# A change to a kernel

A Trainium2 kernel in Tile for eight cores. Each change is traced through the code before it is run; then its result is given, and at the end why.

## The inputs

From the reference program:

~~~python
D_MODEL = 2048
BATCH = 1
SEQ = 256
DEPTH = 1
MLSTM_HEADS = 4
MLSTM_QK_DIM = 256
MLSTM_V_DIM = 512
MLSTM_QK_WIDTH = MLSTM_HEADS * MLSTM_QK_DIM
MLSTM_WIDTH = MLSTM_HEADS * MLSTM_V_DIM
CHUNK = 64
N_GATE_COLS = 4 * MLSTM_HEADS
LRU_WIDTH = D_MODEL
LRU_BLOCKS = 16
LRU_BLOCK_DIM = LRU_WIDTH // LRU_BLOCKS
LRU_C = 8.0
CONV_W = 4
CONV_LEFT = 2
N_DIR = 2
NORM_EPS = 1e-6
N_IN = 2 * MLSTM_QK_WIDTH + 3 * MLSTM_WIDTH + N_GATE_COLS + 2 * LRU_WIDTH + 2 * D_MODEL
kernel_name = "hybrid_mlstm_rglru_gated_parallel_encoder"
_drawn_inputs = setup_float32
def setup_float32(seed: int = 0) -> dict:
    key = jax.random.key(0)
    ks = jax.random.split(key, 16)
    f32 = jnp.float32
    nrm = lambda k, shape, scale: jax.random.normal(k, shape, f32) * scale
    x = jax.random.normal(ks[0], (BATCH, SEQ, D_MODEL), f32)
    norm_g = 1.0 + nrm(ks[1], (DEPTH, D_MODEL), 0.02)
    w_in = nrm(ks[2], (DEPTH, D_MODEL, N_IN), D_MODEL ** -0.5)
    i_bias = nrm(ks[3], (DEPTH, 2 * MLSTM_HEADS), 0.1)
    f_bias = 3.0 + 3.0 * jax.random.uniform(ks[4], (DEPTH, 2 * MLSTM_HEADS), f32)
    b_if = jnp.concatenate([i_bias, f_bias], axis=-1)
    head_g = 1.0 + nrm(ks[5], (DEPTH, MLSTM_WIDTH), 0.02)
    conv_w = nrm(ks[6], (DEPTH, CONV_W, LRU_WIDTH), CONV_W ** -0.5)
    conv_b = nrm(ks[7], (DEPTH, LRU_WIDTH), 0.02)
    w_rg = nrm(ks[8], (DEPTH, N_DIR, 2, LRU_BLOCKS, LRU_BLOCK_DIM, LRU_BLOCK_DIM), LRU_BLOCK_DIM ** -0.5)
    b_rg = nrm(ks[9], (DEPTH, N_DIR, 2, LRU_WIDTH), 0.02)
    u = jax.random.uniform(ks[10], (DEPTH, N_DIR, LRU_WIDTH), f32, 0.9, 0.999)
    lru_lambda = jnp.log(u) - jnp.log1p(-u)
    w_branch_a = nrm(ks[11], (DEPTH, MLSTM_WIDTH, D_MODEL), MLSTM_WIDTH ** -0.5)
    w_branch_b = nrm(ks[12], (DEPTH, LRU_WIDTH, D_MODEL), LRU_WIDTH ** -0.5)
    w_out = nrm(ks[13], (DEPTH, D_MODEL, D_MODEL), D_MODEL ** -0.5)
    final_g = 1.0 + nrm(ks[14], (D_MODEL,), 0.02)
    return {"x": x, "norm_g": norm_g, "w_in": w_in, "b_if": b_if, "head_g": head_g,
            "conv_w": conv_w, "conv_b": conv_b, "w_rg": w_rg, "b_rg": b_rg,
            "lru_lambda": lru_lambda, "w_branch_a": w_branch_a, "w_branch_b": w_branch_b,
            "w_out": w_out, "final_g": final_g}
def setup_float32(seed=0):
    import zlib
    import numpy as np
    out = dict(_drawn_inputs(seed))
    spreads = {}
    factors = {'norm_g': 4.261, 'head_g': 8.0, 'b_rg': 8.0, 'final_g': 2.783}
    for name, (base, spread) in spreads.items():
        noise = np.random.default_rng([zlib.crc32(name.encode()), seed]).standard_normal(out[name].shape)
        drawn = base * np.exp(spread * noise) if base else spread * noise
        out[name] = __import__('jax').numpy.asarray(drawn.astype(out[name].dtype))
    for name, factor in factors.items():
        out[name] = (out[name] * factor).astype(out[name].dtype)
    return out
def setup_inputs():
    return {k: jnp.asarray(v).astype(jnp.bfloat16) for k, v in setup_float32(0).items()}
~~~

## The kernel

This version passes the check below. Lines that stand in the diff are not repeated here, as marked.

~~~python
import concourse.bass as bass
from concourse import mybir
from concourse.kernels.custom_comms.operand import DstId, remote_transfer
from concourse.libnrt import (
    PhysicalAddress,
    get_dma_mask_from_physical,
    logical_to_physical_core_id,
)
GROUPS = [list(range(8))]
RANK = ("core_a", "core_b", "hbm")
BF = mybir.dt.bfloat16
F32 = mybir.dt.float32
F32R = mybir.dt.float32r
ALU = mybir.AluOpType
ACT = mybir.ActivationFunctionType
P = 128
EPS = 1e-6
NEG = -1e30
DEPTH = 3
def input_shard_spec():
    return {
        "head_g": (None, RANK),
        "conv_w": (None, None, RANK),
        "conv_b": (None, RANK),
        "w_rg": (None, None, None, RANK, None, None),
        "b_rg": (None, None, None, RANK),
        "lru_lambda": (None, None, RANK),
        "w_branch_a": (None, None, RANK),
        "w_branch_b": (None, None, RANK),
        "w_out": (None, None, RANK),
        "final_g": (RANK,),
    }
def _phys(arm):
    return [
        logical_to_physical_core_id(q, arm.node_id_4 & 1, trn_type="TRN2")
        for q in range(128)
    ]
def _to(arm, rank, mask, sem, src, dst):
    lg = arm.logical % 128
    pd = _phys(arm)[lg - lg % 8 + rank]
    reach = get_dma_mask_from_physical(arm.pa.phys, pd)
    mask = mask & reach
    assert mask, (lg, rank)
    pa = PhysicalAddress.from_phys(pd)
    return remote_transfer(
        dst_ids=[DstId(rid=pa.rid, pnc=pa.pnc)],
        dma_engine_mask=mask,
        remote_sem=sem.sem,
        src=src,
        dst=dst,
    )
def kernel(tc, ins, outs):
    nc = tc.nc
    out = outs[0]
    POOL = mybir.EngineType.Pool
    with (
        tc.sbuf_pool(name="sb", bufs=1) as sb,
        tc.sbuf_pool(name="wp", bufs=1) as wp,
        tc.psum_pool(name="pj", bufs=3) as pj,
        tc.psum_pool(name="tp", bufs=2) as tp,
        tc.psum_pool(name="ms", bufs=3) as ms,
    ):
        def T(shape, dt, name):
            return sb.tile(shape, dt, name=name)
        qk = T([P, 2, 2, 256], F32R, "qk")
# ... lines 66 to 94 stand in the diff
    nc.scalar.dma_start(out=ng[:], in_=ins["norm_g"][0].rearrange("(k p) -> k p", p=P))
# ... lines 96 to 129 stand in the diff
    ones_b = T([P, P], BF, "ones_b")
    up = T([P, P], BF, "up")
# ... lines 132 to 138 stand in the diff
    G.dma_start(out=vr[12:20], in_=ins["b_rg"][0].rearrange("d g (b p) -> (d g b) p", p=P))
    G.dma_start(out=vr[0:2], in_=r2(ins["head_g"][0]))
    bif = T([P, 16], BF, "bif")
# ... lines 142 to 156 stand in the diff
    PE.transpose(gp[:], ng[:], idb[:16, :16])
    gcol = T([P, 16], F32, "gcol")
# ... lines 159 to 194 stand in the diff
    G.memset(mkF[:], 0.0)
    G.memset(mkB[:], 0.0)
    G.affine_select(out=mkF[:, P:], in_=zf[:], pattern=[[-1, P]], compare_op=ALU.is_ge,
# ... lines 198 to 250 stand in the diff
            self.w, self.rhs = w, rhs
        def mm(self, c, k0=0, k1=16):
# ... lines 253 to 287 stand in the diff
    for b in range(2):
        S.activation(acc[0][:, b], xpad[:, b, 0:256], ACT.Identity, scale=cw(0, b),
                     bias=vec[:, 10 + b:11 + b])
    for b in range(2):
        V.scalar_tensor_tensor(out=acc[1][:, b], in0=xpad[:, b, 1:257], scalar=cw(1, b),
                               in1=acc[0][:, b], op0=ALU.mult, op1=ALU.add)
    for b in range(2):
        V.scalar_tensor_tensor(out=acc[0][:, b], in0=xpad[:, b, 2:258], scalar=cw(2, b),
                               in1=acc[1][:, b], op0=ALU.mult, op1=ALU.add)
# ... lines 297 to 304 stand in the diff
    def L(shape, dt, name):
        return lb.tile(shape, dt, name=name)
    for arm in tc.SwitchCoreId([POOL], n=256):
        r = arm.logical % 8
        cc.remote_dma_fused([
            _to(arm, r, 0x00FF, sems[0], mqk[:], qk[:, r & 1]),
# ... lines 311 to 328 stand in the diff
        return e
    def tanh_half(e, name):
        t_ = L([P, 2, 256], BF, name)
        S.activation(t_[:], e[:], ACT.Tanh, scale=0.5)
# ... lines 333 to 341 stand in the diff
    nm = T([P, 4], F32, "nm")
    den = T([P, 4], F32, "den")
    blocks = [
        (0, 0, 0, slice(0, P), mkF[:, P:]),
        (1, 0, 1, slice(0, 256), mkF[:]),
        (2, 1, 0, slice(0, 256), mkB[:]),
        (3, 1, 1, slice(P, 256), mkB[:, :P]),
    ]
    for i, d, j, r, mk in blocks:
        V.tensor_tensor(out=am[:, i, r], in0=ap_[:, d, r], in1=mk, op=ALU.add)
    for i, d, j, r, mk in blocks:
        V.tensor_reduce(out=mrow[:, i:i + 1], in_=am[:, i, r], axis=AX.X, op=ALU.max)
    V.tensor_scalar(mrow[:], mrow[:], 0.0, None, op0=ALU.max)
    V.tensor_scalar(nm[:], mrow[:], -1.0, None, op0=ALU.mult)
    bd = bc[:].rearrange("p t d -> p d t")
    em = T([P, 4], F32, "em")
    V.tensor_tensor(out=em[:].rearrange("p (d t) -> p d t", d=2),
                    in0=bd, in1=mrow[:].rearrange("p (d t) -> p d t", d=2), op=ALU.subtract)
# ... lines 360 to 375 stand in the diff
    V.scalar_tensor_tensor(out=nm[:], in0=den[:], scalar=-1.0, in1=den[:], op0=ALU.mult, op1=ALU.max)
    V.tensor_tensor(out=nm[:], in0=nm[:], in1=em[:], op=ALU.max)
    rd = T([P, 4], F32, "rd")
    V.reciprocal(rd[:], nm[:])
    pm = L([P, 2, 256], BF, "pm")
    V.tensor_scalar(pm[:, 0, :], gm[:, 2, :], rd[:, 2:3], None, op0=ALU.mult)
    V.tensor_scalar(pm[:, 1, :], gm[:, 1, :], rd[:, 1:2], None, op0=ALU.mult)
    V.scalar_tensor_tensor(out=pm[:, 0, :P], in0=gm[:, 0, :P], scalar=rd[:, 0:1], in1=pm[:, 0, :P],
# ... lines 384 to 411 stand in the diff
    hp = ms.tile([P, 2, 256], F32, name="m")
    for c in range(2):
        for s in range(2):
            PE.matmul(hp[:, c, :], lhsT=vb[s][:, c * P:(c + 1) * P], rhs=pT[:, s, :],
                      start=(s == 0), stop=(s == 1))
    hsq = L([P, 2, 256], BF, "hsq")
    S.activation(hsq[:], hp[:], ACT.Square)
    hv = L([P, 2, 256], F32, "hv")
    V.tensor_copy(hv[:], hp[:])
    pz = Proj(wz)
    pz.mm(0)
    sp2 = ms.tile([P, 2], F32, name="m")
    for j in range(2):
        for c in range(2):
# ... lines 426 to 432 stand in the diff
    cc.wait_inc(sems[1], 16, acquire=[ssr[:]])
# ... lines 434 to 439 stand in the diff
            if d == 0:
                V.tensor_tensor_scan(out=hl[:, 0, sl], data0=a[:, 0, sl], data1=u[:, 0, sl], initial=0.0,
                                     op0=ALU.mult, op1=ALU.add)
            else:
                V.tensor_tensor_scan(out=hl[:, 1, sl][:, ::-1], data0=a[:, 1, sl][:, ::-1],
                                     data1=u[:, 1, sl][:, ::-1], initial=0.0, op0=ALU.mult, op1=ALU.add)
    hb = T([P, 512], F32, "hb")
# ... lines 447 to 465 stand in the diff
    tz = tanh_half(z, "tz")
    goz = L([P, 512], BF, "goz")
    gz = L([P, 512], F32, "gz")
    V.scalar_tensor_tensor(out=gz[:], in0=fl(tz), scalar=1.0, in1=fl(z), op0=ALU.add, op1=ALU.mult)
    V.scalar_tensor_tensor(out=gz[:], in0=fl(to), scalar=1.0, in1=gz[:], op0=ALU.add, op1=ALU.mult)
    hs = L([P, 2, 256], F32, "hs")
    ya = L([P, 512], BF, "ya")
    for c in range(2):
# ... lines 474 to 483 stand in the diff
    ga = evac(pga.ps, "ga")
# ... lines 485 to 538 stand in the diff
~~~

## The check

Each version is built for the chip and then run in the instruction-level simulator with its race detector on. The run must end, and the outputs must be finite and agree with the reference within bounds. A version can fail by a data race, a semaphore race, a deadlock, NaN or inf, wrong values, a read of memory that it has not written, or a refusal by the build. The simulator fills memory that was never written with NaN and refuses most reads of bytes that still belong to an earlier tile. Tile gives a tile its slot at its first write; tiles of one tag take their slots in the order in which the code first writes them, while other ready work may be reordered; a deadlock over slots is found when the kernel is built.

## Change 1, to the kernel above

~~~diff
--- before.py
+++ after.py
@@ -66,29 +66,32 @@
         ssr = T([P, 2], F32, "ssr")
         Ya = T([P, 8, 512], BF, "Ya")
         Yb = T([P, 8, 512], BF, "Yb")
-        Mg = [T([P, 8, 256], BF, f"Mg{c}") for c in range(2)]
-        Rt = [T([P, 8, 258], BF, f"Rt{t}") for t in range(2)]
+        Mg = [T([P, 8, 2, P], BF, "Mg0"), T([P, 8, P], BF, "Mg1"), T([P, 8, P], BF, "Mg2")]
+        Rt = [T([P, 8, 256], BF, "Rt0"), T([P, 8, P], BF, "Rt1"), T([P, 8, P], BF, "Rt2")]
+        Rs = [T([P, 8, 4], BF, f"Rs{t}") for t in range(2)]
         with tc.collective(
             replica_groups=GROUPS,
-            shared_outs=[qk[:], ssr[:], Ya[:], Yb[:], Mg[0][:], Mg[1][:], Rt[0][:], Rt[1][:]],
-            sems=8,
+            shared_outs=[t[:] for t in [qk, ssr, Ya, Yb] + Mg + Rt + Rs],
+            sems=12,
         ) as cc, tc.manual_schedule():
-            _body(tc, nc, ins, out, cc, T, wp, pj, tp, ms, qk, ssr, Ya, Yb, Mg, Rt, POOL)
-def _body(tc, nc, ins, out, cc, T, wp, pj, tp, ms, qk, ssr, Ya, Yb, Mg, Rt, POOL):
+            _body(tc, nc, ins, out, cc, T, wp, pj, tp, ms, qk, ssr, Ya, Yb, Mg, Rt, Rs, POOL)
+def _body(tc, nc, ins, out, cc, T, wp, pj, tp, ms, qk, ssr, Ya, Yb, Mg, Rt, Rs, POOL):
     early = tc.sbuf_pool(name="early", bufs=1)
     eb = early.__enter__()
     def E(shape, dt, name):
         return eb.tile(shape, dt, name=name)
     V, S, G, PE = nc.vector, nc.scalar, nc.gpsimd, nc.tensor
     AX = mybir.AxisListType
-    pid = nc.sync.partition_id()
-    pidv = nc.vector.partition_id()
     sems = cc.sems
     x = ins["x"][0].rearrange("(t p) d -> p t d", p=P)
     win = ins["w_in"][0].rearrange("(k p) n -> p k n", p=P)
-    xt = [E([P, 2, 1024], BF, f"x{h}") for h in range(2)]
-    for h in range(2):
-        nc.sync.dma_start(out=xt[h][:], in_=x[:, :, h * 1024:(h + 1) * 1024])
+    xt = E([P, 2, 2048], BF, "xt")
+    def xload(c):
+        nc.sync.dma_start(out=xt[:, :, c * 512:(c + 1) * 512], in_=x[:, :, c * 512:(c + 1) * 512])
+    for c in range(3):
+        xload(c)
+    pid = nc.sync.partition_id()
+    pidv = nc.vector.partition_id()
     ng = E([16, P], BF, "ng")
     vr = T([24, P], BF, "vr")
     r2 = lambda ap: ap.rearrange("(b p) -> b p", p=P)
@@ -96,34 +99,38 @@
     nc.scalar.dma_start(out=vr[20:24], in_=ins["lru_lambda"][0].rearrange("d (b p) -> (d b) p", p=P))
     nc.scalar.dma_start(out=vr[2:10], in_=ins["conv_w"][0].rearrange("t (b p) -> (t b) p", p=P))
     loads = []
-    def load(dst, src):
+    def load(dst, src, after=None):
         i = nc.sync.dma_start(out=dst, in_=src)
-        if len(loads) >= DEPTH:
+        for dep in ([loads[-DEPTH]] if len(loads) >= DEPTH else []) + ([after] if after else []):
             tc.add_manual_dep(
-                i.ins, loads[-DEPTH].ins.name,
+                i.ins, dep.ins.name,
                 mybir.DependencyInfo(mybir.DependencyClass.Sync, mybir.DependencyReason.DATA),
-                reason="bounded number of loads in flight")
+                reason="bounded number of loads in flight, behind exchanges that are due")
         loads.append(i)
         return i
     wsl = [wp.tile([P, 16, 272 if i == 0 else 256], BF, name=f"w{i}") for i in range(6)]
-    def wload(slot, view):
-        for h in range(2):
-            load(wsl[slot][:, h * 8:h * 8 + 8, 0:256], view[:, h * 8:h * 8 + 8])
+    def whalf(slot, view, h, after=None):
+        load(wsl[slot][:, h * 8:h * 8 + 8, 0:256], view[:, h * 8:h * 8 + 8], after)
+    def wload(slot, view, after=None):
+        whalf(slot, view, 0, after)
+        whalf(slot, view, 1)
         return wsl[slot]
     def cols(base):
         return win[:, :, bass.ds(pid * 256 + base, 256)]
     def rows(name):
         return ins[name][0].rearrange("(k p) n -> p k n", p=P)
+    wxb = wsl[1]
+    whalf(1, cols(8208), 0)
+    xload(3)
+    whalf(1, cols(8208), 1)
     load(wsl[0][:, :, 256:272], win[:, :, 8192:8208])
     wv = wload(0, cols(2048))
-    wxb = wload(1, cols(8208))
     wqk = wload(2, win[:, :, bass.ds((pid % 2) * 1024 + (pid // 2) * 256, 256)])
     wrg = T([P, 2, 2, 2, P], BF, "wrg")
     for d in range(2):
         load(wrg[:, d], ins["w_rg"][0, d].rearrange("g b c e -> c g b e"))
     wzb = wload(3, cols(10256))
     wo = wload(4, cols(4096))
-    wz = wload(5, cols(6144))
     idb = T([P, P], BF, "idb")
     idf = T([P, P], F32, "idf")
     zf = T([P, P], F32, "zf")
@@ -132,7 +139,13 @@
     lo = T([P, P], BF, "lo")
     mkF = T([P, 256], F32, "mkF")
     mkB = T([P, 256], F32, "mkB")
+    quart = T([P, 1], F32, "quart")
+    mhalf = T([P, 2], F32, "mhalf")
+    warm = T([P, 1], F32, "warm")
     G.memset(ones_b[:], 1.0)
+    G.memset(quart[:], 0.25 + 2.0 ** -25)
+    G.memset(mhalf[:], -0.5)
+    S.activation(warm[:], quart[:], ACT.Softplus)
     G.affine_select(out=idb[:], in_=ones_b[:], pattern=[[-1, P]], compare_op=ALU.is_equal,
                     fill=0.0, base=0, channel_multiplier=1)
     G.dma_start(out=vr[10:12], in_=r2(ins["conv_b"][0]))
@@ -142,15 +155,13 @@
     G.dma_start(out=bif[:], in_=ins["b_if"][0].partition_broadcast(P))
     fg = T([P, 256], BF, "fg")
     G.dma_start(out=fg[:], in_=ins["final_g"][:].partition_broadcast(P))
-    mhalf = T([P, 2], F32, "mhalf")
-    G.memset(mhalf[:], -0.5)
     G.tensor_copy(idf[:], idb[:])
+    id2 = T([P, P], BF, "id2")
+    G.tensor_tensor(out=id2[:], in0=idb[:], in1=idb[:], op=ALU.add)
     G.affine_select(out=up[:], in_=ones_b[:], pattern=[[1, P]], compare_op=ALU.is_ge,
                     fill=0.0, base=0, channel_multiplier=-1)
     G.affine_select(out=lo[:], in_=ones_b[:], pattern=[[-1, P]], compare_op=ALU.is_ge,
                     fill=0.0, base=0, channel_multiplier=1)
-    quart = T([P, 1], F32, "quart")
-    G.memset(quart[:], 0.25 + 2.0 ** -25)
     xpad = T([P, 2, 260], F32, "xpad")
     G.memset(xpad[:], 0.0)
     gp = ms.tile([P, 16], BF, name="m")
@@ -159,36 +170,50 @@
     V.tensor_copy(gcol[:], gp[:])
     hT = T([P, 16, 256], BF, "hT")
     hR = E([P, 16, 256], F32R, "hR")
-    sq = T([P, 4], F32, "sq")
+    sq = T([P, 2, 2], F32, "sq")
     junk = [E([P, 1024], BF, f"junk{i}") for i in range(2)]
-    pts = []
-    def sumsq(h):
-        S.activation(junk[0][:], xt[h][:, 0, :], ACT.Square, accum_out=sq[:, h:h + 1])
-        V.scalar_tensor_tensor(out=junk[1][:], in0=xt[h][:, 1, :], scalar=1.0, in1=xt[h][:, 1, :],
-                               op0=ALU.mult, op1=ALU.mult, accum_out=sq[:, 2 + h:3 + h])
+    pts = [tp.tile([P, 4, 256], BF, name="t") if i < 2 else ms.tile([P, 4, 256], BF, name="m") for i in range(4)]
+    def transposes(k4):
+        for kk in range(4):
+            c = (k4 * 4 + kk) * P
+            for t in range(2):
+                PE.transpose(pts[k4][:, kk, t * P:(t + 1) * P], xt[:, t, c:c + P], idb[:])
     def evacs(dst, k4):
         for kk in range(4):
             k = k4 * 4 + kk
-            if k % 2:
+            if k4 % 2:
                 S.activation(dst[:, k, :], pts[k4][:, kk, :], ACT.Copy, scale=gcol[:, k:k + 1])
             else:
                 V.tensor_scalar(dst[:, k, :], pts[k4][:, kk, :], gcol[:, k:k + 1], None, op0=ALU.mult)
-    for k4 in range(4):
-        pt = tp.tile([P, 4, 256], BF, name="t") if k4 < 2 else ms.tile([P, 4, 256], BF, name="m")
-        pts.append(pt)
-        for kk in range(4):
-            k = k4 * 4 + kk
-            for t in range(2):
-                c = (k % 8) * P
-                PE.transpose(pt[:, kk, t * P:(t + 1) * P], xt[k // 8][:, t, c:c + P], idb[:])
-    for k4 in range(4):
-        evacs(hT, k4)
+    def sumsq(h):
+        S.activation(junk[0][:], xt[:, 0, h * 1024:(h + 1) * 1024], ACT.Square, accum_out=sq[:, h, 0:1])
+        xv = xt[:, 1, h * 1024:(h + 1) * 1024]
+        V.scalar_tensor_tensor(out=junk[1][:], in0=xv, scalar=1.0, in1=xv,
+                               op0=ALU.mult, op1=ALU.mult, accum_out=sq[:, h, 1:2])
+    transposes(0)
+    transposes(1)
+    transposes(2)
+    pxb = [pj.tile([P, 256], F32, name="p") for _ in range(2)]
+    def xbmm(c, k0, k1):
+        for k in range(k0, k1):
+            PE.matmul(pxb[c][:], lhsT=wxb[:, k, c * P:(c + 1) * P], rhs=hT[:, k, :],
+                      start=(k == 0), stop=(k == 15))
+    evacs(hT, 0)
+    evacs(hT, 1)
     sumsq(0)
+    xbmm(0, 0, 8)
+    transposes(3)
+    xbmm(1, 0, 8)
+    evacs(hT, 2)
+    evacs(hT, 3)
+    xbmm(0, 8, 16)
+    xbmm(1, 8, 16)
     sumsq(1)
     rst = T([P, 2], F32, "rst")
-    sqv = sq[:].rearrange("p (t h) -> p t h", h=2)
-    V.tensor_tensor(out=rst[:], in0=sqv[:, :, 0], in1=sqv[:, :, 1], op=ALU.add)
+    V.tensor_tensor(out=rst[:], in0=sq[:, 0], in1=sq[:, 1], op=ALU.add)
     V.tensor_scalar(rst[:], rst[:], 1.0 / 2048, EPS, op0=ALU.mult, op1=ALU.add)
+    evacs(hR, 0)
+    evacs(hR, 1)
     rstd = T([P, 2], F32, "rstd")
     G.tensor_tensor(out=rstd[:], in0=rst[:], in1=mhalf[:], op=ALU.pow)
     G.memset(zf[:], 0.0)
@@ -198,53 +223,6 @@
                     fill=NEG, base=0, channel_multiplier=1)
     G.affine_select(out=mkB[:, :P], in_=zf[:], pattern=[[1, P]], compare_op=ALU.is_ge,
                     fill=NEG, base=0, channel_multiplier=-1)
-    vg = [pj.tile([P, 272], F32, name="p") for _ in range(2)]
-    for kh in range(2):
-        for t in range(2):
-            for k in range(kh * 8, kh * 8 + 8):
-                PE.matmul(vg[t][:], lhsT=hT[:, k, t * P:(t + 1) * P], rhs=wv[:, k, :],
-                          start=(k == 0), stop=(k == 15))
-    vp = ms.tile([P, 24], BF, name="m")
-    PE.transpose(vp[:], vr[:], idb[:24, :24])
-    rp = ms.tile([P, 256], F32, name="m")
-    vec = T([P, 24], F32, "vec")
-    V.tensor_copy(vec[:], vp[:])
-    lam = vec[:, 20:24]
-    gt = T([P, 2, 4], F32, "gt")
-    hsel = bass.ds(pidv // 2, 4, step=4)
-    gr = [T([P, 16], F32, f"gr{t}") for t in range(2)]
-    for t in range(2):
-        V.scalar_tensor_tensor(out=gr[t][:], in0=vg[t][:, 256:272], scalar=rstd[:, t:t + 1], in1=bif[:],
-                               op0=ALU.mult, op1=ALU.add)
-    for t in range(2):
-        V.tensor_copy(gt[:, t, :], gr[t][:, hsel])
-    ig, fgt = gt[:, :, 0:2], gt[:, :, 2:4]
-    le = T([P, 4], F32, "le")
-    S.activation(le[:], lam, ACT.Softplus, scale=-1.0)
-    fe = T([P, 2, 2], F32, "fe")
-    S.activation(fe[:], fgt, ACT.Softplus, scale=-1.0)
-    lfs = T([P, 3, 2, 2], BF, "lfs")
-    lr = T([P, 2, 2], F32, "lr")
-    V.tensor_copy(lfs[:, 0], fe[:])
-    V.tensor_tensor(out=lr[:], in0=fe[:], in1=lfs[:, 0], op=ALU.subtract)
-    V.tensor_copy(lfs[:, 1], lr[:])
-    V.tensor_tensor(out=lfs[:, 2], in0=lr[:], in1=lfs[:, 1], op=ALU.subtract)
-    for t in range(2):
-        PE.transpose(rp[:, t * P:(t + 1) * P], rstd[:, t:t + 1].to_broadcast([P, P]), idf[:])
-    rrow = T([P, 256], F32, "rrow")
-    V.tensor_copy(rrow[:], rp[:])
-    rrow2 = rrow[:].unsqueeze(1).to_broadcast([P, 2, 256])
-    vb = [T([P, 256], BF, f"vb{t}") for t in range(2)]
-    for t in range(2):
-        S.activation(vb[t][:], vg[t][:, 0:256], ACT.Copy, scale=rstd[:, t:t + 1])
-    for k4 in range(4):
-        evacs(hR, k4)
-    brh = T([P, 8], F32, "brh")
-    V.tensor_scalar(brh[:], vec[:, 12:20], 0.5, None, op0=ALU.mult)
-    hg4 = T([P, 2], F32, "hg4")
-    V.tensor_scalar(hg4[:], vec[:, 0:2], 0.25, None, op0=ALU.mult)
-    hc = T([P, 4], F32, "hc")
-    V.tensor_scalar(hc[:], le[:], -4.0, None, op0=ALU.mult)
     class Proj:
         def __init__(self, w, rhs=hT):
             self.ps = pj.tile([P, 2, 256], F32, name="p")
@@ -253,35 +231,35 @@
             for k in range(k0, k1):
                 PE.matmul(self.ps[:, c, :], lhsT=self.w[:, k, c * P:(c + 1) * P], rhs=self.rhs[:, k, :],
                           start=(k == 0), stop=(k == 15))
-    pxb = Proj(wxb)
-    pxb.mm(0)
-    pxb.mm(1)
-    wR = E([P, 16, 256], F32R, "wR")
-    G.tensor_copy(wR[:, 0:4, :], wqk[:, 0:4, :])
-    G.tensor_copy(wR[:, 4:8, :], wqk[:, 4:8, :])
-    G.tensor_copy(wR[:, 8:12, :], wqk[:, 8:12, :])
-    S.copy(wR[:, 12:16, :], wqk[:, 12:16, :])
-    bp = ms.tile([P, 2, 2, 3], F32, name="m")
-    part = lambda t, d: lfs[:, :, t, d]
-    PE.matmul(bp[:, 0, 0, :], lhsT=up[:], rhs=part(0, 0), start=True, stop=True)
-    PE.matmul(bp[:, 1, 0, :], lhsT=up[:], rhs=part(1, 0), start=True, stop=False)
-    PE.matmul(bp[:, 1, 0, :], lhsT=ones_b[:], rhs=part(0, 0), start=False, stop=True)
-    PE.matmul(bp[:, 1, 1, :], lhsT=lo[:], rhs=part(1, 1), start=True, stop=True)
-    PE.matmul(bp[:, 0, 1, :], lhsT=lo[:], rhs=part(0, 1), start=True, stop=False)
-    PE.matmul(bp[:, 0, 1, :], lhsT=ones_b[:], rhs=part(1, 1), start=False, stop=True)
-    bc = T([P, 2, 2], F32, "bc")
-    V.tensor_reduce(out=bc[:], in_=bp[:], axis=AX.X, op=ALU.add)
-    ac = T([P, 2, 2], F32, "ac")
-    V.tensor_tensor(out=ac[:], in0=ig, in1=bc[:], op=ALU.add)
-    pqk = Proj(wR, hR)
-    pqk.mm(0)
-    ap_ = ms.tile([P, 2, 256], F32, name="m")
-    for d in range(2):
+    vp = ms.tile([P, 24], BF, name="m")
+    PE.transpose(vp[:], vr[:], idb[:24, :24])
+    rp = ms.tile([P, 256], F32, name="m")
+    for t in range(2):
+        PE.transpose(rp[:, t * P:(t + 1) * P], rstd[:, t:t + 1].to_broadcast([P, P]), idf[:])
+    vec = T([P, 24], F32, "vec")
+    V.tensor_copy(vec[:], vp[:])
+    lam = vec[:, 20:24]
+    brh = T([P, 8], F32, "brh")
+    V.tensor_scalar(brh[:], vec[:, 12:20], 0.5, None, op0=ALU.mult)
+    hg4 = T([P, 2], F32, "hg4")
+    V.tensor_scalar(hg4[:], vec[:, 0:2], 0.25, None, op0=ALU.mult)
+    le = T([P, 4], F32, "le")
+    S.activation(le[:], lam, ACT.Softplus, scale=-1.0)
+    evacs(hR, 2)
+    evacs(hR, 3)
+    hc = T([P, 4], F32, "hc")
+    V.tensor_scalar(hc[:], le[:], -4.0, None, op0=ALU.mult)
+    rrow = T([P, 256], F32, "rrow")
+    V.tensor_copy(rrow[:], rp[:])
+    rrow2 = rrow[:].unsqueeze(1).to_broadcast([P, 2, 256])
+    vg = [pj.tile([P, 272], F32, name="p") for _ in range(2)]
+    for kh in range(2):
         for t in range(2):
-            PE.transpose(ap_[:, d, t * P:(t + 1) * P],
-                         ac[:, t, d:d + 1].to_broadcast([P, P]), idf[:])
-    pqk.mm(1)
-    V.tensor_tensor(out=xpad[:, :, 2:258], in0=pxb.ps[:], in1=rrow2, op=ALU.mult)
+            for k in range(kh * 8, kh * 8 + 8):
+                PE.matmul(vg[t][:], lhsT=hT[:, k, t * P:(t + 1) * P], rhs=wv[:, k, :],
+                          start=(k == 0), stop=(k == 15))
+    for b in range(2):
+        V.tensor_tensor(out=xpad[:, b, 2:258], in0=pxb[b][:], in1=rrow[:], op=ALU.mult)
     xc = T([P, 2, 256], BF, "xc")
     acc = [T([P, 2, 256], F32, f"acc{i}") for i in range(2)]
     cw = lambda t, b: vec[:, 2 + 2 * t + b:3 + 2 * t + b]
@@ -297,8 +275,64 @@
     for b in range(2):
         V.scalar_tensor_tensor(out=xc[:, b], in0=xpad[:, b, 3:259], scalar=cw(3, b),
                                in1=acc[0][:, b], op0=ALU.mult, op1=ALU.add)
+    wR = E([P, 16, 256], F32R, "wR")
+    G.tensor_copy(wR[:, 0:4, :], wqk[:, 0:4, :])
+    G.tensor_copy(wR[:, 4:8, :], wqk[:, 4:8, :])
+    G.tensor_copy(wR[:, 8:12, :], wqk[:, 8:12, :])
+    S.copy(wR[:, 12:16, :], wqk[:, 12:16, :])
+    gt = T([P, 2, 4], F32, "gt")
+    hsel = bass.ds(pidv // 2, 4, step=4)
+    gr = [T([P, 16], F32, f"gr{t}") for t in range(2)]
+    for t in range(2):
+        V.scalar_tensor_tensor(out=gr[t][:], in0=vg[t][:, 256:272], scalar=rstd[:, t:t + 1], in1=bif[:],
+                               op0=ALU.mult, op1=ALU.add)
+    for t in range(2):
+        V.tensor_copy(gt[:, t, :], gr[t][:, hsel])
+    ig, fgt = gt[:, :, 0:2], gt[:, :, 2:4]
+    fe = T([P, 2, 2], F32, "fe")
+    S.activation(fe[:], fgt, ACT.Softplus, scale=-1.0)
+    vb = [T([P, 256], BF, f"vb{t}") for t in range(2)]
+    for t in range(2):
+        S.activation(vb[t][:], vg[t][:, 0:256], ACT.Copy, scale=rstd[:, t:t + 1])
+    lfs = T([P, 3, 2, 2], BF, "lfs")
+    lr = T([P, 2, 2], F32, "lr")
+    V.tensor_copy(lfs[:, 0], fe[:])
+    V.tensor_tensor(out=lr[:], in0=fe[:], in1=lfs[:, 0], op=ALU.subtract)
+    V.tensor_copy(lfs[:, 1], lr[:])
+    V.tensor_tensor(out=lfs[:, 2], in0=lr[:], in1=lfs[:, 1], op=ALU.subtract)
+    th = T([P, 2, 2, 512], F32, "th")
+    a = T([P, 2, 512], F32, "a")
+    def gates(g):
+        for d in range(2):
+            gp2 = ms.tile([P, 2, 256], F32, name="m")
+            for b in range(2):
+                PE.matmul(gp2[:, b, :], lhsT=wrg[:, d, g, b, :], rhs=xc[:, b, :], start=True, stop=True)
+            for b in range(2):
+                S.activation(th[:, d, g, b * 256:(b + 1) * 256], gp2[:, b, :], ACT.Tanh,
+                             scale=0.5, bias=brh[:, d * 4 + g * 2 + b:d * 4 + g * 2 + b + 1])
+    pqk = Proj(wR, hR)
+    pqk.mm(0)
+    gates(0)
+    for d in range(2):
+        for b in range(2):
+            sl = slice(b * 256, (b + 1) * 256)
+            h_ = hc[:, d * 2 + b:d * 2 + b + 1]
+            S.activation(a[:, d, sl], th[:, d, 0, sl], ACT.Exp, scale=h_, bias=h_)
+    pqk.mm(1)
+    bp = ms.tile([P, 2, 2, 3], F32, name="m")
+    part = lambda t, d: lfs[:, :, t, d]
+    PE.matmul(bp[:, 0, 0, :], lhsT=up[:], rhs=part(0, 0), start=True, stop=True)
+    PE.matmul(bp[:, 1, 0, :], lhsT=up[:], rhs=part(1, 0), start=True, stop=False)
+    PE.matmul(bp[:, 1, 0, :], lhsT=ones_b[:], rhs=part(0, 0), start=False, stop=True)
+    PE.matmul(bp[:, 1, 1, :], lhsT=lo[:], rhs=part(1, 1), start=True, stop=True)
+    PE.matmul(bp[:, 0, 1, :], lhsT=lo[:], rhs=part(0, 1), start=True, stop=False)
+    PE.matmul(bp[:, 0, 1, :], lhsT=ones_b[:], rhs=part(1, 1), start=False, stop=True)
+    bc = T([P, 2, 2], F32, "bc")
+    V.tensor_reduce(out=bc[:], in_=bp[:], axis=AX.X, op=ALU.add)
+    ac = T([P, 2, 2], F32, "ac")
+    V.tensor_tensor(out=ac[:], in0=ig, in1=bc[:], op=ALU.add)
     mqk = T([P, 2, 256], F32R, "mqk")
-    V.tensor_tensor(out=mqk[:], in0=pqk.ps[:], in1=rrow2, op=ALU.mult)
+    imqk = V.tensor_tensor(out=mqk[:], in0=pqk.ps[:], in1=rrow2, op=ALU.mult)
     early.__exit__(None, None, None)
     late = tc.sbuf_pool(name="late", bufs=1)
     lb = late.__enter__()
@@ -311,18 +345,12 @@
             _to(arm, r ^ 1, 0xFF00, sems[0], mqk[:], qk[:, r & 1]),
         ])
     cc.wait_inc(sems[0], 16, acquire=[qk[:]])
-    wga = wload(0, cols(12304))
-    wgb = wload(1, cols(14352))
+    wz = wload(5, cols(6144), after=imqk)
+    wga = wload(1, cols(12304))
+    wgb = wload(0, cols(14352))
     wbb = wload(2, rows("w_branch_b"))
-    th = T([P, 2, 2, 512], F32, "th")
-    def gates(g):
-        for d in range(2):
-            gp2 = ms.tile([P, 2, 256], F32, name="m")
-            for b in range(2):
-                PE.matmul(gp2[:, b, :], lhsT=wrg[:, d, g, b, :], rhs=xc[:, b, :], start=True, stop=True)
-            for b in range(2):
-                S.activation(th[:, d, g, b * 256:(b + 1) * 256], gp2[:, b, :], ACT.Tanh,
-                             scale=0.5, bias=brh[:, d * 4 + g * 2 + b:d * 4 + g * 2 + b + 1])
+    xo = T([P, 2, 256], BF, "xo")
+    load(xo[:], x[:, :, bass.ds(pid * 256, 256)])
     def evac(ps, name):
         e = L([P, 2, 256], BF, name)
         V.tensor_tensor(out=e[:], in0=ps[:], in1=rrow2, op=ALU.mult)
@@ -333,9 +361,13 @@
         return t_
     fl = lambda t_: t_[:].rearrange("p c s -> p (c s)")
     pzb = Proj(wzb)
-    pzb.mm(0, 0, 8)
-    gates(0)
-    pzb.mm(0, 8, 16)
+    pzb.mm(0, 0, 6)
+    ap_ = ms.tile([P, 2, 256], F32, name="m")
+    for d in range(2):
+        for t in range(2):
+            PE.transpose(ap_[:, d, t * P:(t + 1) * P],
+                         ac[:, t, d:d + 1].to_broadcast([P, P]), idf[:])
+    pzb.mm(0, 6, 16)
     am = T([P, 4, 256], F32, "am")
     wt = gm = am
     mrow = T([P, 4], F32, "mrow")
@@ -360,16 +392,19 @@
     for i, d, j, r, mk in blocks:
         S.activation(wt[:, i, r], am[:, i, r], ACT.Exp, bias=nm[:, i:i + 1])
     S.activation(em[:], em[:], ACT.Exp)
-    pzb.mm(1)
+    a2 = T([P, 2, 512], F32, "a2")
+    for d in range(2):
+        V.scalar_tensor_tensor(out=a2[:, d], in0=a[:, d], scalar=1.0, in1=a[:, d],
+                               op0=ALU.min, op1=ALU.mult)
     gates(1)
     sp = ms.tile([P, 2, 256], F32, name="m")
     for j in range(2):
         for dt in range(2):
             PE.matmul(sp[:, j, :], lhsT=qk[:, 0, dt, j * P:(j + 1) * P], rhs=qk[:, 1, dt, :],
                       start=(dt == 0), stop=(dt == 1))
+    pzb.mm(1)
     po = Proj(wo)
     po.mm(0)
-    zb = evac(pzb.ps, "zb")
     for i, d, j, r, mk in blocks:
         V.scalar_tensor_tensor(out=gm[:, i, r], in0=sp[:, j, r], scalar=1.0 / 16, in1=wt[:, i, r],
                                op0=ALU.mult, op1=ALU.mult, accum_out=den[:, i:i + 1])
@@ -384,28 +419,19 @@
                            op0=ALU.mult, op1=ALU.add)
     V.scalar_tensor_tensor(out=pm[:, 1, P:], in0=gm[:, 3, P:], scalar=rd[:, 3:4], in1=pm[:, 1, P:],
                            op0=ALU.mult, op1=ALU.add)
-    a = T([P, 2, 512], F32, "a")
-    a2 = T([P, 2, 512], F32, "a2")
+    zb = evac(pzb.ps, "zb")
     u = T([P, 2, 512], F32, "u")
     xcf = xc[:].rearrange("p b s -> p (b s)")
     tzb = tanh_half(zb, "tzb")
-    for d in range(2):
-        for b in range(2):
-            sl = slice(b * 256, (b + 1) * 256)
-            h_ = hc[:, d * 2 + b:d * 2 + b + 1]
-            S.activation(a[:, d, sl], th[:, d, 0, sl], ACT.Exp, scale=h_, bias=h_)
-    for d in range(2):
-        V.scalar_tensor_tensor(out=a2[:, d], in0=a[:, d], scalar=1.0, in1=a[:, d],
-                               op0=ALU.min, op1=ALU.mult)
     ptp = tp.tile([P, 2, 256], BF, name="t")
     for s in range(2):
         for j in range(2):
             PE.transpose(ptp[:, s, j * P:(j + 1) * P], pm[:, j, s * P:(s + 1) * P], idb[:])
     pT = L([P, 2, 256], BF, "pT")
-    S.copy(pT[:], ptp[:])
     for d in range(2):
         V.scalar_tensor_tensor(out=u[:, d], in0=th[:, d, 1], scalar=1.0, in1=xcf, op0=ALU.add, op1=ALU.mult)
         S.activation(a2[:, d], a2[:, d], ACT.Sqrt, bias=quart[:], scale=-0.25)
+    S.copy(pT[:], ptp[:])
     gzb = L([P, 512], BF, "gzb")
     V.scalar_tensor_tensor(out=gzb[:], in0=fl(tzb), scalar=1.0, in1=fl(zb), op0=ALU.add, op1=ALU.mult)
     po.mm(1)
@@ -426,7 +452,7 @@
             PE.matmul(sp2[:, j:j + 1], lhsT=hsq[:, c, j * P:(j + 1) * P], rhs=ones_b[:, 0:1],
                       start=(c == 0), stop=(c == 1))
     ssl = T([P, 2], F32, "ssl")
-    V.tensor_copy(ssl[:], sp2[:])
+    issl = V.tensor_copy(ssl[:], sp2[:])
     for arm in tc.SwitchCoreId([POOL], n=256):
         r = arm.logical % 8
         cc.remote_dma_fused([_to(arm, r ^ 1, 0xFFFF, sems[1], ssl[:], ssr[:])])
@@ -434,6 +460,12 @@
     pz.mm(1)
     hl = T([P, 2, 512], F32, "hl")
     for d in range(2):
+        if d == 1:
+            hn = T([P, 2], F32, "hn")
+            V.tensor_tensor(out=hn[:], in0=ssl[:], in1=ssr[:], op=ALU.add)
+            V.tensor_scalar(hn[:], hn[:], 1.0 / 512, EPS, op0=ALU.mult, op1=ALU.add)
+            hr = T([P, 2], F32, "hr")
+            G.tensor_tensor(out=hr[:], in0=hn[:], in1=mhalf[:], op=ALU.pow)
         V.tensor_tensor(out=u[:, d], in0=u[:, d], in1=a2[:, d], op=ALU.mult)
         for b in range(2):
             sl = slice(b * 256, (b + 1) * 256)
@@ -447,19 +479,14 @@
     V.tensor_tensor(out=hb[:], in0=hl[:, 0], in1=hl[:, 1], op=ALU.add)
     yb = L([P, 512], BF, "yb")
     V.scalar_tensor_tensor(out=yb[:], in0=hb[:], scalar=0.5, in1=gzb[:], op0=ALU.mult, op1=ALU.mult)
-    hn = T([P, 2], F32, "hn")
-    V.tensor_tensor(out=hn[:], in0=ssl[:], in1=ssr[:], op=ALU.add)
-    V.tensor_scalar(hn[:], hn[:], 1.0 / 512, EPS, op0=ALU.mult, op1=ALU.add)
-    hr = T([P, 2], F32, "hr")
-    G.tensor_tensor(out=hr[:], in0=hn[:], in1=mhalf[:], op=ALU.pow)
     inc = cc.remote_dma_broadcast_einops(Yb[:], yb[:], remote_sem=sems[2], repeat="R p f -> S p R f")
     cc.wait_inc(sems[2], inc, acquire=[Yb[:]])
     pga = Proj(wga)
     pga.mm(0)
+    pga.mm(1)
     hrp = ms.tile([P, 256], F32, name="m")
     for t in range(2):
         PE.transpose(hrp[:, t * P:(t + 1) * P], hr[:, t:t + 1].to_broadcast([P, P]), idf[:])
-    pga.mm(1)
     o = evac(po.ps, "o")
     to = tanh_half(o, "to")
     z = evac(pz.ps, "z")
@@ -474,10 +501,10 @@
         V.scalar_tensor_tensor(out=hs[:, c], in0=hv[:, c], scalar=hg4[:, c:c + 1], in1=hrp[:],
                                op0=ALU.mult, op1=ALU.mult)
         sl = slice(c * 256, (c + 1) * 256)
-        V.tensor_tensor(out=ya[:, sl], in0=hs[:, c], in1=gz[:, sl], op=ALU.mult)
+        iya = V.tensor_tensor(out=ya[:, sl], in0=hs[:, c], in1=gz[:, sl], op=ALU.mult)
     inc = cc.remote_dma_broadcast_einops(Ya[:], ya[:], remote_sem=sems[3], repeat="R p f -> S p R f")
     cc.wait_inc(sems[3], inc, acquire=[Ya[:]])
-    wba = wload(0, rows("w_branch_a"))
+    wba = wload(3, rows("w_branch_a"), after=issl)
     pgb = Proj(wgb)
     pgb.mm(0)
     pgb.mm(1)
@@ -485,54 +512,101 @@
     tga = tanh_half(ga, "tga")
     gb = evac(pgb.ps, "gb")
     tgb = tanh_half(gb, "tgb")
-    wout = wload(1, rows("w_out"))
-    xo = T([P, 2, 256], BF, "xo")
-    load(xo[:], x[:, :, bass.ds(pid * 256, 256)])
-    def branch(w, Y, c):
-        ps = pj.tile([P, 256], F32, name="p")
+    wout = wload(4, rows("w_out"), after=iya)
+    warm2 = T([P, 1], F32, "warm2")
+    S.activation(warm2[:], quart[:], ACT.Sqrt)
+    epsc = T([P, 1], F32, "epsc")
+    G.memset(epsc[:], EPS)
+    def branch(ps, w, Y, c, t):
         for k in range(16):
-            PE.matmul(ps[:], lhsT=w[:, k, c * P:(c + 1) * P],
-                      rhs=Y[:, k // 2, (k % 2) * 256:(k % 2 + 1) * 256],
+            PE.matmul(ps, lhsT=w[:, k, c * P:(c + 1) * P],
+                      rhs=Y[:, k // 2, (k % 2) * 256 + t * P:(k % 2) * 256 + (t + 1) * P],
                       start=(k == 0), stop=(k == 15))
-        return ps
-    m2 = L([P, 2, 256], F32, "m2")
+    def gated(dst, g, ps):
+        V.scalar_tensor_tensor(out=dst, in0=g, scalar=1.0, in1=ps, op0=ALU.add, op1=ALU.mult)
+    def merged(i, t, cs, m2, psa):
+        m1 = L([P, len(cs), P], F32, f"m1{i}")
+        gated(m1[:], tga[:, cs[0]:cs[-1] + 1, t * P:(t + 1) * P], psa)
+        m = L([P, len(cs) * P], BF, f"mm{i}")
+        V.tensor_tensor(out=m[:].rearrange("p (c s) -> p c s", s=P), in0=m1[:], in1=m2, op=ALU.add)
+        if len(cs) == 2:
+            dst, src, pat = Mg[i][:].rearrange("p r c s -> p r (c s)"), m[:], "R p f -> S p R f"
+        else:
+            dst, src, pat = Mg[i][:], m[:], "R p f -> S p R f"
+        inc = cc.remote_dma_broadcast_einops(dst, src, remote_sem=sems[4 + i], repeat=pat)
+        cc.wait_inc(sems[4 + i], inc, acquire=[Mg[i][:]])
+    m2 = [L([P, 2, P], F32, f"m2{t}") for t in range(2)]
+    for t in range(2):
+        psb = pj.tile([P, 2, P], F32, name="p")
+        for c in range(2):
+            branch(psb[:, c, :], wbb, Yb, c, t)
+        gated(m2[t][:], tgb[:, :, t * P:(t + 1) * P], psb[:])
+        if t == 0:
+            psa = pj.tile([P, 2, P], F32, name="p")
+            for c in range(2):
+                branch(psa[:, c, :], wba, Ya, c, t)
+            merged(0, 0, [0, 1], m2[0][:], psa[:])
+        else:
+            for c in range(2):
+                psa = pj.tile([P, 1, P], F32, name="p")
+                branch(psa[:, 0, :], wba, Ya, c, t)
+                merged(1 + c, 1, [c], m2[1][:, c:c + 1, :], psa[:])
+    op0 = pj.tile([P, 256], F32, name="p")
+    op1 = [tp.tile([P, P], F32, name="t") for _ in range(2)]
+    PE.matmul(op0[:], lhsT=id2[:], rhs=xo[:, 0, :], start=True, stop=False)
     for c in range(2):
-        ps = branch(wbb, Yb, c)
-        V.scalar_tensor_tensor(out=m2[:, c], in0=tgb[:, c], scalar=1.0, in1=ps[:], op0=ALU.add, op1=ALU.mult)
+        for r in range(8):
+            PE.matmul(op0[:], lhsT=Mg[0][:, r, c, :], rhs=wout[:, r * 2 + c, :],
+                      start=False, stop=(c == 1 and r == 7))
+    for h in range(2):
+        PE.matmul(op1[h][:], lhsT=id2[:], rhs=xo[:, 1, h * P:(h + 1) * P], start=True, stop=False)
     for c in range(2):
-        ps = branch(wba, Ya, c)
-        m1 = L([P, 256], F32, f"m1{c}")
-        V.scalar_tensor_tensor(out=m1[:], in0=tga[:, c], scalar=1.0, in1=ps[:], op0=ALU.add, op1=ALU.mult)
-        m = L([P, 256], BF, f"mm{c}")
-        V.tensor_tensor(out=m[:], in0=m1[:], in1=m2[:, c], op=ALU.add)
-        inc = cc.remote_dma_broadcast_einops(Mg[c][:], m[:], remote_sem=sems[4 + c], repeat="R p f -> S p R f")
-        cc.wait_inc(sems[4 + c], inc, acquire=[Mg[c][:]])
-    op = [pj.tile([P, 256], F32, name="p") for _ in range(2)]
-    for c in range(2):
-        for t in range(2):
+        for h in range(2):
             for r in range(8):
-                PE.matmul(op[t][:], lhsT=Mg[c][:, r, t * P:(t + 1) * P], rhs=wout[:, r * 2 + c, :],
-                          start=(c == 0 and r == 0), stop=(c == 1 and r == 7))
+                PE.matmul(op1[h][:], lhsT=Mg[1 + c][:, r, :], rhs=wout[:, r * 2 + c, h * P:(h + 1) * P],
+                          start=False, stop=(c == 1 and r == 7))
+    def send(i, dst, src):
+        inc = cc.remote_dma_broadcast_einops(dst, src, remote_sem=sems[i], repeat="R p f -> S p R f")
+        cc.wait_inc(sems[i], inc, acquire=[dst])
+    yss = T([P, 4], F32, "yss")
+    def scaled(i, ps, f0, f1):
+        sd = L([P, f1 - f0], BF, f"sd{i}")
+        V.scalar_tensor_tensor(out=sd[:], in0=ps, scalar=0.5, in1=fg[:, f0:f1], op0=ALU.mult, op1=ALU.mult)
+        send(7 + i, Rt[i][:], sd[:])
+    def square(i, ps):
+        jk = L([P, ps.shape[-1]], BF, f"jk{i}")
+        S.activation(jk[:], ps, ACT.Square, scale=0.5, accum_out=yss[:, i:i + 1])
+    def send_ss(t, lo_, hi_):
+        ss = L([P, 4], BF, f"ss{t}")
+        V.tensor_copy(ss[:, 0:2], yss[:, lo_:hi_])
+        V.tensor_tensor(out=ss[:, 2:4], in0=yss[:, lo_:hi_], in1=ss[:, 0:2], op=ALU.subtract)
+        send(10 + t, Rs[t][:], ss[:])
     of = out[0].rearrange("(t p) (r f) -> t p r f", p=P, f=256)
-    for t in range(2):
-        y = L([P, 256], F32, f"y{t}")
-        V.scalar_tensor_tensor(out=y[:], in0=op[t][:], scalar=0.5, in1=xo[:, t], op0=ALU.mult, op1=ALU.add)
-        sd = L([P, 258], BF, f"sd{t}")
-        jk = L([P, 256], BF, f"jk{t}")
-        yss = T([P, 1], F32, f"yss{t}")
-        S.activation(jk[:], y[:], ACT.Square, accum_out=yss[:])
-        V.tensor_tensor(out=sd[:, 0:256], in0=y[:], in1=fg[:], op=ALU.mult)
-        V.tensor_copy(sd[:, 256:257], yss[:])
-        V.tensor_tensor(out=sd[:, 257:258], in0=yss[:], in1=sd[:, 256:257], op=ALU.subtract)
-        inc = cc.remote_dma_broadcast_einops(Rt[t][:], sd[:], remote_sem=sems[6 + t], repeat="R p f -> S p R f")
-        cc.wait_inc(sems[6 + t], inc, acquire=[Rt[t][:]])
-    for t in range(2):
+    frs = []
+    def rms(t):
         fs = T([P, 1], F32, f"fs{t}")
-        V.tensor_reduce(out=fs[:], in_=Rt[t][:, :, 256:258], axis=AX.XY, op=ALU.add)
-        V.tensor_scalar(fs[:], fs[:], 1.0 / 2048, EPS, op0=ALU.mult, op1=ALU.add)
+        V.tensor_reduce(out=fs[:], in_=Rs[t][:], axis=AX.XY, op=ALU.add)
+        S.activation(fs[:], fs[:], ACT.Sqrt, scale=1.0 / 2048, bias=epsc[:])
         fr = T([P, 1], F32, f"fr{t}")
-        G.tensor_tensor(out=fr[:], in0=fs[:], in1=mhalf[:, 0:1], op=ALU.pow)
-        fo = L([P, 8, 256], BF, f"fo{t}")
-        V.tensor_scalar(fo[:], Rt[t][:, :, 0:256], fr[:], None, op0=ALU.mult)
-        nc.sync.dma_start(out=of[t], in_=fo[:])
+        V.reciprocal(fr[:], fs[:])
+        frs.append(fr)
+    scaled(0, op0[:], 0, 256)
+    square(0, op0[:])
+    V.tensor_copy(yss[:, 1:2], zf[:, 0:1])
+    send_ss(0, 0, 2)
+    scaled(1, op1[0][:], 0, P)
+    square(2, op1[0][:])
+    scaled(2, op1[1][:], P, 256)
+    square(3, op1[1][:])
+    rms(0)
+    send_ss(1, 2, 4)
+    fo = [L([P, 8, 256], BF, f"fo{t}") for t in range(2)]
+    V.tensor_scalar(fo[0][:], Rt[0][:], frs[0][:], None, op0=ALU.mult)
+    nc.sync.dma_start(out=of[0], in_=fo[0][:])
+    rms(1)
+    for rr in range(2):
+        rs = slice(rr * 4, rr * 4 + 4)
+        for h in range(2):
+            V.tensor_scalar(fo[1][:, rs, h * P:(h + 1) * P], Rt[1 + h][:, rs], frs[1][:], None, op0=ALU.mult)
+        nc.sync.dma_start(out=of[1][:, rs], in_=fo[1][:, rs])
     late.__exit__(None, None, None)
~~~

### Trace

1. Hunks, in order.
- Shared tiles: `Mg` becomes [P,8,2,P], [P,8,P], [P,8,P]; `Rt` becomes 256, P, P wide; `Rs` is new; `sems` 8 to 12.
- Front: `xt` is one tile, loaded in four 512-column parts; `pid` is read later. `load` takes `after`; `wxb` halves surround `xload(3)`; the `wz` load moves.
- Constants: `quart` and `mhalf` earlier, new `warm`, `id2`.
- `sq` is [P,2,2]; transposes, evacuations and `pxb` (two pj tiles) interleave.
- The `vg`, `vp`, `rp`, conv, `wR`, gate, `bp`, `pqk` blocks are reordered; `gates(0)` and `a` move before `pqk.mm(1)`.
- After the exchange: slots 1, 0, 2 for `wga`, `wgb`, `wbb`; early `xo`; `ap_`, `a2`, `zb`, `S.copy(pT)` moved; `hn`/`hr` go inside the scan loop.
- Tail: `wba` slot 3, `wout` slot 4, branches by token half, residual through `id2`, separate sends of values and sums, Sqrt plus reciprocal.

2. Front data. Transpose k4 reads columns `(k4 * 4 + kk) * P`: k4=0 covers 0..511, k4=2 1024..1535, k4=3 1536..2047. Each is exactly one `xload` part. `transposes(3)` follows `xload(3)` in code. `sumsq(1)` reads 1024..2047, all loaded. `sq[:, h, 0:1]` and `sq[:, h, 1:2]` hold token tiles 0 and 1 of half h, so `sq[:, 0]` + `sq[:, 1]` gives [P,2] by token tile, as `rst` needs. `gcol` is written before the first evacuation.

3. `warm` reads `quart`, which is memset two lines earlier. `mhalf` is memset before `rstd`. `id2` adds `idb` to itself in SBUF on GpSimd: legal, and 2.0 is exact in BF16. `epsc` is memset before `rms`.

4. Loads. `load` waits for `loads[-3]` and perhaps `after`. Could the sync queue deadlock? `wz` waits for `imqk`, which needs `pqk`, hence `wR`, hence `wqk`; `wqk`, `wrg`, `wzb`, `wo` are all queued ahead of `wz`. `wba` waits for `issl`, whose chain needs `wz`, queued ahead. `wout` waits for `iya`, which needs `po`, `pz`, `ssr`: `wo` and `wz` are ahead. No added edge points to a later load.

5. Weight slots. Slot 1 held `wxb`, last read by `xbmm(1, 8, 16)`; `wga` then fills it. Slot 0 held `wv`, last read by `vg`; `wgb` fills columns 0:256, and `Proj` reads c*P up to 255. Slot 2 is read by the four `wR` copies before `wbb`. Slot 3 is read by `pzb.mm(1)` before `wba`; slot 4 by `po.mm(1)` before `wout`. All overwrites stand after their reads in code, and Tile orders them.

6. Tag "p", three slots A, B, C: pxb0=A, pxb1=B, vg0=C. `vg[1]` is first written before the line that reads `pxb[0]`. Is that a cycle? Its release is `V.tensor_tensor(out=xpad[:, b, 2:258], in0=pxb[b][:], in1=rrow[:], ...)`. That line needs completed `xbmm` and `rrow`; `rrow` needs `rp`, transposed on TensorE before `vg`. Nothing on Vector ahead of it needs `vg`. TensorE waits while Vector goes on, then vg1=A. `pqk`=B follows both `xpad` lines; `pzb`=C follows `gr` and `vb`; `po`=A, `pz`=B after `mqk`, `pga`=C after `zb`.

7. Tag "m": gp, pts2, pts3 fill three slots. `vp` takes gp's slot after `gcol`. `rp` is written before `V.tensor_copy(vec[:], vp[:])` in code. A cycle? That copy needs `vp` only; ahead of it Vector has `evacs(hR, 0)`, reading `pts[0]`. On ScalarE, `le` needs `vec` and stands before `evacs(hR, 3)`, but neither blocks the copy. So `rp` gets vp's slot. gp2 twice, `bp`, `ap_`, gp2 twice and `sp` each find an earlier tile whose reader precedes. This and step 6 are true waits without a cycle, provided other engines proceed past a blocked one, as Tile's slot rule says.

8. Accumulation. The Trainium skill's PSUM page says `first_mm` clears the bits of a whole bank and quadrant, so two open groups that both use `first_mm` must not share one. `pxb[0]` and `pxb[1]` are interleaved (k 0..7, 0..7, 8..15, 8..15), but are separate tiles. `psb[:, 0, :]` finishes all 16 k before `psb[:, 1, :]` starts; the data of c=0 stays. `op1[0]` and `op1[1]` are open together, in two tp slots. `pqk` c=0 closes before `gates(0)`; `pzb` pauses at k=6 while `ap_` uses another bank.

9. Moved reads. `gates(0)` reads `xc`, `wrg`, `brh`, all written earlier. `a` reads `th[:, d, 0]` and `hc`, itself after `le`. `a2` follows `a` and precedes its Sqrt. `zb` comes after `pzb.mm(1)` and before `tzb`. Inside the loop, `hn` reads `ssr` after `cc.wait_inc(sems[1], 16, acquire=[ssr[:]])` and `hr` is written before `hrp` reads it.

10. Merge sends. i=0: `m1` [P,2,P], `m` [P,256], destination [P,8,(c s)] 256 wide. i=1 and 2: `m1` [P,1,P], `m2[1][:, c:c + 1, :]`, `m` [P,128], destination 128. Semaphores 4, 5, 6. In `branch`, k=15, t=1 reads `Y[:, 7, 384:512]`, the last block. Only one input of each `gated` is PSUM.

11. Output product. Channel block k = r*2+c pairs `Mg[0][:, r, c, :]` with `wout[:, r * 2 + c, :]`; r=7, c=1 gives 15. For t=1, `Mg[1 + c][:, r, :]` matches. The opening matmul puts 2x in the bank with `start=True`, later ones have `start=False`; 0.5 times the total is x + 0.5*product, the old y. `xo` is loaded well before. tp tiles reuse slots released by `hR` evacuations and `S.copy(pT)`.

12. Sums. `square` gives (0.5 ps)² sums: columns 0, 2, 3 of `yss`; column 1 is copied from `zf`, memset to zero. `send_ss(0, 0, 2)` and `send_ss(1, 2, 4)` read only written columns. `ss` holds two BF16 highs and two lows; summing [8,4] restores the total. Indices: 7,8,9 for `Rt`, 10,11 for `Rs`; the largest is 11 of 12, none repeated. Vector and ScalarE both read `op0`'s bank; could they collide? Tile's tracker serializes two engines on one bank of a tensor.

13. Finish. sqrt(fs/2048 + EPS), then reciprocal, replaces the power; the Trainium skill's ScalarE page reports measured sqrt error of 58 ULP, far under BF16 rounding. `fo[1][:, rs, h * P:(h + 1) * P]` takes `Rt[1 + h][:, rs]`, [P,4,128]; h 0 and 1 cover all 256 columns of the 4 ranks in `rs` before each store, and rr 0 and 1 together cover all 8 ranks. Each `Rt` read follows its acquire.

14. Space. `Mg` stays 8192 bytes, `Rt` falls from 8256 to 8192, `Rs` adds 128, `id2` 256; `xt` equals the two old halves. Growth is small. PSUM is 3+2+3 = 8 banks.

15. Weighing. No ordering, value or initialization fault was found. The riskiest new accesses are the first writes of `rp` and `vg[1]`, both ahead in code of the read that releases their slots; the `vec` copy and the `xpad` line close them, depending on nothing behind the blocked TensorE instruction. A stricter treatment under `manual_schedule` is the residual risk. The forecast is a pass.

Verdict before the run: it passes the check (chance of passing: 81 in 100).

### Result

The version passed the check.

## Why change 1 passed

A near version read memory that it had not written, or went out of bounds:

~~~text
concourse.bass_interp.WorkerFailure: Worker process crashed during simulation: 1 (exit code 1), 2 (exit code 1), 3 (exit code 1), 4 (exit code 1), 5 (exit code 1), 6 (exit code 1), 7 (exit code 1), 8 (exit code 1)
Worker 1 raised RuntimeError: Attempt to read data for sbuf tensor hT_197 (id: 44) accessed memory that's uninitialized
(The other workers' errors are in this exception's `raised`, and on stderr.)
~~~

From that version to this one:

~~~diff
--- before.py
+++ after.py
@@ -199,14 +199,14 @@
             PE.matmul(pxb[c][:], lhsT=wxb[:, k, c * P:(c + 1) * P], rhs=hT[:, k, :],
                       start=(k == 0), stop=(k == 15))
+    evacs(hT, 0)
+    evacs(hT, 1)
+    sumsq(0)
     xbmm(0, 0, 8)
     transposes(3)
     xbmm(1, 0, 8)
+    evacs(hT, 2)
+    evacs(hT, 3)
     xbmm(0, 8, 16)
     xbmm(1, 8, 16)
-    evacs(hT, 0)
-    evacs(hT, 1)
-    sumsq(0)
-    evacs(hT, 2)
-    evacs(hT, 3)
     sumsq(1)
     rst = T([P, 2], F32, "rst")
~~~

The change could most easily have broken where `hT` is filled and read. `xbmm(0, 0, 8)` and `xbmm(1, 0, 8)` read `hT[:, k, :]` for k 0 to 7. `evacs(hT, 0)` writes k 0 to 3 and `evacs(hT, 1)` writes k 4 to 7, and both stand above the first `xbmm`. `evacs(hT, 2)` and `evacs(hT, 3)` write k 8 to 15 and stand above `xbmm(0, 8, 16)`.

The near version put all four `evacs(hT, ...)` calls below all four `xbmm` calls. Its matmuls therefore had no earlier writer of `hT` to depend on. The message names `hT_197` as uninitialized memory, which is that read; the first is likely k=0 of `xbmm(0, 0, 8)`.

The rule comes from the code and the message: a read takes the bytes that earlier lines of the code wrote. Tile derives its waits from that access history and does not move a later write ahead of a read.

The front also fits the sources: `transposes(3)` reads columns 1536 to 2047, after `xload(3)`, and `evacs(hT, 3)` follows it.

On a chip. No chip run of this version is shown, and a pass in the simulator leaves that open.

The trace in hindsight. No step decided it directly: step 2 matched `xt` columns to the loads, and step 8 listed the k order of `xbmm`, but neither set the `hT` writes against the `hT` reads. The order is right in the code, so the pass stood on a check that was not written down.

`rp` is the fifth "m" tile; `gp`, `pts[2]`, `pts[3]` and `vp` precede it. Step 7 gives it the slot of `vp`; the run does not print whether it took that one or the slot of `pts[2]`. Step 15 holds either way: the first write of `rp` stands ahead in the code of both releasing reads, `V.tensor_copy(vec[:], vp[:])` and `evacs(hR, 2)`. Both run on Vector, and nothing ahead of them there needs `rp`.

The result settles the slot doubts about `rp` and `vg[1]`.

To carry over. When evacuations and the matmuls that consume them are interleaved in pieces, list for each matmul call the k range it reads and the call above it that wrote those k.
